# A change to a kernel

A Trainium2 kernel in Tile. Each change is traced through the code before it is run; then its result is given, and at the end why.

## The inputs

From the reference program:

~~~python
D_MODEL = 1024
BATCH = 1
SEQ = 1024
DEPTH = 2
N_MIXERS = 4
GROUP_W = D_MODEL // N_MIXERS
HEAD_DIM = 64
N_HEADS = GROUP_W // HEAD_DIM
NORM_EPS = 1e-6
RWKV_W_RANK = 32
RWKV_A_RANK = 32
RWKV_G_RANK = 64
RWKV_GN_EPS = 64e-5
SB_BLOCK = 128
ML_CHUNK = 64
ML_CONV = 4
GATE_CAP = 15.0
DSA_BLOCK = 128
IDX_HEADS = 4
IDX_DIM = 32
TOPK_MAX = 256
ROPE_THETA = 10000.0
N_GROUPS = 4
EXP_PER_GROUP = 8
N_EXPERTS = N_GROUPS * EXP_PER_GROUP
EXPERT_FF = D_MODEL // 2
TOP_IN_GROUP = 2
MOE_BLOCK = 128
A_SIZES = (GROUP_W, GROUP_W, GROUP_W, RWKV_W_RANK, RWKV_A_RANK, RWKV_G_RANK)
B_SIZES = (GROUP_W, GROUP_W, GROUP_W)
C_SIZES = (GROUP_W, GROUP_W, GROUP_W, GROUP_W, N_HEADS, N_HEADS)
D_SIZES = (GROUP_W, HEAD_DIM, HEAD_DIM, IDX_HEADS * IDX_DIM, IDX_DIM, IDX_HEADS)
A_COLS = sum(A_SIZES)
B_COLS = sum(B_SIZES)
C_COLS = sum(C_SIZES)
D_COLS = sum(D_SIZES)
P_TOTAL = A_COLS + B_COLS + C_COLS + D_COLS
kernel_name = "hymba_style_rwkv7_stickbreak_mlstm_dsa_hmoe"
~~~

The reference program's inputs, by name, type and shape:

~~~text
x: float32 [1, 1024, 1024]
c: float32 [1, 1024]
ada_w: float32 [2, 1024, 6144]
ada_b: float32 [2, 6144]
norm1_g: float32 [2, 1024]
norm2_g: float32 [2, 1024]
w_in: float32 [2, 1024, 3244]
rk_mu: float32 [2, 896]
rk_w0: float32 [2, 256]
rk_w2: float32 [2, 32, 256]
rk_a0: float32 [2, 256]
rk_a2: float32 [2, 32, 256]
rk_g2: float32 [2, 64, 256]
rk_kk: float32 [2, 256]
rk_ka: float32 [2, 256]
rk_rk: float32 [2, 256]
rk_ln_g: float32 [2, 256]
rk_ln_b: float32 [2, 256]
sb_norm_g: float32 [2, 256]
ml_conv_w: float32 [2, 4, 512]
ml_conv_b: float32 [2, 512]
ml_ig_b: float32 [2, 4]
ml_fg_b: float32 [2, 4]
ml_norm_g: float32 [2, 256]
ds_qn_g: float32 [2, 64]
ds_kn_g: float32 [2, 64]
ds_out_g: float32 [2, 256]
w_out: float32 [2, 1024, 1024]
moe_wg: float32 [2, 1024, 4]
moe_bg: float32 [2, 4]
moe_we: float32 [2, 1024, 32]
moe_be: float32 [2, 32]
moe_w1: float32 [2, 32, 1024, 512]
moe_w3: float32 [2, 32, 1024, 512]
moe_w2: float32 [2, 32, 512, 1024]
~~~

## The kernel

This version passes the check below. Parts that the changes do not touch are left out, as marked.

~~~python
import math
from contextlib import ExitStack
import numpy as np
import concourse.bass as bass
import concourse.tile as tile
from concourse import mybir
from concourse._compat import with_exitstack
F32 = mybir.dt.float32
F32R = mybir.dt.float32r
BF16 = mybir.dt.bfloat16
I32 = mybir.dt.int32
U32 = mybir.dt.uint32
# ... lines 13 to 18 left out
P = 128
S = 1024
D = 1024
NT = 8
L_LAYERS = 2
SLOT = 1056
NEG = -1.0e30
A0, B0, C0, D0 = 0, 896, 1664, 2696
# ... lines 27 to 30 left out
PARAM_ROWS = [("mu", 7), ("w0", 2), ("a0", 2), ("kk", 2), ("ka", 2), ("rk", 2), ("lng", 2), ("lnb", 2),
              ("sbg", 2), ("cw", 16), ("cb", 4), ("mlg", 2), ("dsg", 2), ("n1", 8), ("n2", 8)]
PARAM_OFF = {}
_o = 0
for _n, _k in PARAM_ROWS:
    PARAM_OFF[_n] = _o
# ... lines 37 to 74 left out
class K:
    def __init__(self, ctx, tc, nbig, nmed, consts_dram):
        self.tc, self.nc, self.n = tc, tc.nc, 0
        self.ctx = ctx
        self.bigp = ctx.enter_context(tc.tile_pool(name="big", bufs=nbig))
        self.medp = ctx.enter_context(tc.tile_pool(name="med", bufs=nmed))
        self.cp = ctx.enter_context(tc.tile_pool(name="cp", bufs=1))
# ... lines 82 to 96 left out
    def big(self, name, cols=SLOT, dt=F32):
        t = self.bigp.tile([P, cols], dt, tag="big", name=self.uid(name))
        return t
    def small(self, name, cols, bufs=2, dt=F32, parts=P):
        if cols > 160:
            return self.medp.tile([parts, cols], dt, tag="med", name=self.uid(name))
        return self.sp.tile([parts, cols], dt, tag=f"s_{name}", name=self.uid(name), bufs=bufs)
    def med(self, name, cols=512, dt=F32):
        return self.small(name, cols, dt=dt)
    def psum(self, tag, cols=512):
        return self.ps.tile([P, cols], F32, tag=tag, name=self.uid(tag), bufs=PSB[tag])
# ... lines 108 to 116 left out
    def tr(self, out, in_):
        n, o = in_.shape[0], in_.base_partition()
        self.pe += n / 1200
        return self.nc.tensor.transpose(out, in_, self.c("ident")[o:o + n, o:o + n])
# ... lines 121 to 136 left out
        V = self.nc.vector
        n = x.shape[1]
        t = self.small(f"nw{n}", n, bufs=4)
        V.tensor_scalar(x, x, eps, None, op0=ALU.add)
        self.act(out, x, AF.Ln)
        self.act(out, out, AF.Exp, scale=-0.5)
        V.tensor_tensor(t, out, out, op=ALU.mult)
        V.tensor_tensor(t, t, x, op=ALU.mult)
        V.tensor_scalar(t, t, -0.5, 1.5, op0=ALU.mult, op1=ALU.add)
        V.tensor_tensor(out, out, t, op=ALU.mult)
# ... lines 147 to 158 left out
    live = [[0.0, total, g] for g, total in streams]
    while live:
        s = min(live, key=lambda x: x[0] / x[1])
        before = k.pe
# ... lines 163 to 171 left out
def drain(gens):
    gens = list(gens)
    while gens:
        for g in list(gens):
            try:
                next(g)
            except StopIteration:
                gens.remove(g)
# ... lines 180 to 184 left out
class Rwkv:
    def __init__(self, k, pc, lw, rst, tk, l):
        self.k, self.pc, self.lw, self.rst = k, pc, lw, rst
# ... lines 188 to 216 left out
    def prep(self, ct, hf):
        k, nc, pc = self.k, self.k.nc, self.pc
        V, G = nc.vector, nc.gpsimd
# ... lines 220 to 242 left out
        G.tensor_scalar(ks, a, pc("ka", ct), pc("oka", ct), op0=ALU.mult, op1=ALU.add)
        V.tensor_tensor(ks, ks, kr, op=ALU.mult)
# ... lines 245 to 247 left out
        mid, fx, e0 = f[:, 0:8], f[:, 8:16], f[:, 24:25]
        V.tensor_copy(mid, c3[:, :, 31])
        V.tensor_tensor(c3, c3, mid.unsqueeze(2).to_broadcast([P, 8, 64]), op=ALU.subtract)
# ... lines 251 to 270 left out
        V.tensor_tensor(kn, kn, a, op=ALU.mult)
        V.tensor_tensor(kn, kn, cs, op=ALU.mult)
# ... lines 273 to 275 left out
        V.tensor_tensor(ks, ks, cs, op=ALU.mult)
# ... lines 277 to 279 left out
        V.tensor_tensor(bon, pb, v, op=ALU.mult)
# ... lines 281 to 283 left out
    def unit(self, ct, hf, nb):
        k, nc, j = self.k, self.k.nc, self.job[ct, hf]
        V, G = nc.vector, nc.gpsimd
        ts = slice(128 * nb, 128 * nb + 128)
        ar, be, ka, v, y = j["ar"][:, nb], j["be"], j["ka"], j["v"], self.y[ct, hf]
        pt = k.psum("pj").rearrange("p (x c) -> p x c", x=4)
        for i, src in enumerate((ar[:, 0, :], be[:, ts], ka[:, ts], v[:, ts])):
# ... lines 291 to 362 left out
        for c, py in zip(ch, pys):
# ... lines 364 to 377 left out
        if nb == 0 and hf:
            s1 = k.small("st", 64, bufs=4)
            V.tensor_scalar(s1, s, j["e0"], None, op0=ALU.mult)
            s = s1
        py = k.psum("b", 128)
        for c in range(2):
# ... lines 384 to 390 left out
            s1 = k.small("st", 64, bufs=4)
# ... lines 392 to 405 left out
    def out(self, ct, hf, part):
        k, pc, j = self.k, self.pc, self.job[ct, hf]
        t = slice(256 * part, 256 * part + 256)
        y, V = self.y[ct, hf][:, t], k.nc.vector
# ... lines 410 to 422 left out
        V.tensor_tensor(y, sq, pg, op=ALU.mult)
        self.done.add((ct, hf, part))
        yield
    def run(self, width=3):
        self.job = {}
        jobs = [(ct, hf) for hf in range(2) for ct in range(2)]
        yield from self.prep(*jobs[0])
        units = [(ct, 0, nb) for ct in range(2) for nb in range(4)] + [(ct, 1, nb) for nb in range(4) for ct in range(2)]
        ahead = {(0, 0, 1): jobs[1], (1, 0, 0): jobs[2], (1, 0, 2): jobs[3]}
        live, side = [], []
        while units or live or side:
            while units and len(live) < width and units[0][:2] in self.job and "bon" in self.job[units[0][:2]]:
                u = units.pop(0)
                live.append((u, self.unit(*u)))
                if u in ahead:
                    side.append(self.prep(*ahead[u]))
            for it in list(live):
                try:
                    next(it[1])
                    yield
                except StopIteration:
                    live.remove(it)
                    if it[0][2] % 2:
                        side.append(self.out(*it[0][:2], it[0][2] // 2))
            for g in list(side):
                try:
                    next(g)
                    yield
                except StopIteration:
                    side.remove(g)
def head_norm(k, y, g, extra=None, eps=None):
    V = k.nc.vector
# ... lines 455 to 462 left out
    V.scalar_tensor_tensor(y, y, g, sq, op0=ALU.mult, op1=ALU.mult)
class Stick:
    def __init__(self, k, pc):
        self.k, self.pc = k, pc
        self.qk, self.y, self.done = {}, {}, set()
    def unit(self, i, h, py):
        k, nc = self.k, self.k.nc
        V, G = nc.vector, nc.gpsimd
# ... lines 471 to 485 left out
        G.tensor_tensor(e[:, dg], e[:, dg], k.c("sl"), op=ALU.mult)
# ... lines 487 to 490 left out
        G.tensor_tensor(z[:, dg], z[:, dg], k.c("sl"), op=ALU.mult)
        yield
        at = e
        for o in range(0, kl, 512):
            n = min(512, kl - o)
            pt = k.psum("a", n)
            for b in range(n // 128):
                k.tr(pt[:, 128 * b:128 * b + 128], z[:, o + 128 * b:o + 128 * b + 128])
# ... lines 499 to 503 left out
    def run(self, tk, l):
        k = self.k
        groups = [(f, ct) for f in range(2) for ct in range(2)]
        self.load(tk, l, *groups[0])
        for g, (f, ct) in enumerate(groups):
            if g > 1:
                self.load(tk, l, f, ct)
            n = 4 * f + 4
            self.v = k.big("sv", 128 * n).rearrange("p (n c) -> p n c", n=n)
            k.nc.sync.dma_start(self.v, tk.pk[l][0:128 * n, 128 * ct:128 * ct + 128].rearrange("(n p) c -> p n c", p=P))
            y = self.y[ct, f] = k.med("yb")
            for i in range(4 * f, 4 * f + 4):
                if i == 2 and g == 0:
                    self.load(tk, l, *groups[1])
                py = k.psum("t", 128)
                gens = [self.unit(i, 2 * ct + h, py) for h in range(2)]
                while gens:
                    for n in list(gens):
                        try:
                            next(n)
                            yield
                        except StopIteration:
                            gens.remove(n)
                k.ev(y[:, 128 * (i % 4):128 * (i % 4) + 128], py)
            head_norm(k, y, self.pc("sbg", ct), eps=self.eps)
            self.done.add((ct, f))
            yield
    def load(self, tk, l, f, ct):
        k = self.k
        rows = lambda j, h, x: tk.rows(l, "b", 4 * x + j)[64 * h:64 * h + 64]
        dma = lambda t, src: k.nc.sync.dma_start(t.bitcast(F32), src)
# ... lines 535 to 549 left out
class Mlstm:
    def __init__(self, k, pc, gb, idb, mneg4, tk, l):
        self.k, self.pc, self.gb = k, pc, gb
# ... lines 553 to 555 left out
        self.gt = k.small("gates", 64, bufs=1)
    def take_t(self, j, h, ps):
        k, nc = self.k, self.k.nc
        V, G = nc.vector, nc.gpsimd
        x, a = k.med("cx", 515), k.med("ca")
        if h == 0:
            G.memset(x[:, 0:3], 0.0)
        else:
            G.tensor_copy(x[:, 0:3], self.x[:, 512:515])
        self.x = x
        k.act(x[:, 3:515], ps)
        w = lambda i: self.pc("cw", 4 * i + j)
        G.tensor_scalar(a, x[:, 3:515], w(3), self.pc("cb", j), op0=ALU.mult, op1=ALU.add)
# ... lines 569 to 578 left out
    def gates(self):
        k, nc = self.k, self.k.nc
        V = nc.vector
# ... lines 582 to 587 left out
        k.tr(pg[0:32, 0:128], g[:, 0:32])
        k.tr(pg[0:32, 128:256], g[:, 32:64])
# ... lines 590 to 594 left out
        V.tensor_tensor_scan(ml, lf, li, initial=NEG, op0=ALU.add, op1=ALU.max)
        yield
        pe = k.psum("b", 128)
        k.tr(pe[0:1, 0:32], b[:, 127:128])
        k.tr(pe[0:1, 32:64], ml[:, 127:128])
# ... lines 600 to 609 left out
        pc = k.psum("b", 128)
        k.mm(pc[0:32, 0:1], row[:, 64:96], one[0:1, 0:1])
        k.mm(pc[0:32, 1:2], row[:, 160:192], one[0:1, 0:1])
        k.mm(pc[:, 2:34], one[0:1, 0:128], row[:, 128:160])
        col = k.small("col", 2, bufs=1, parts=32)
        V.tensor_copy(col, pc[0:32, 0:2])
        self.sold = k.small("sold", 16, bufs=1).rearrange("p (j c) -> p j c", j=2)
        for q in range(2):
            hs = slice(64 * q, 64 * q + 64)
            V.tensor_copy(self.sold[hs], pc[hs, 2:34].rearrange("p (c j q) -> p q j c", j=2, q=2)[:, q])
        yield
        V.scalar_tensor_tensor(m, b, col[:, 0:1], ml, op0=ALU.add, op1=ALU.max)
        V.tensor_tensor(bm, b, m, op=ALU.subtract)
        self.bm = bm
        st = k.small("gst", 128, bufs=1)
# ... lines 625 to 628 left out
        pt = k.psum("b", 128)
        k.tr(pt, st)
        gc = k.small("gcol", 128, bufs=1)
# ... lines 632 to 635 left out
    def chunk(self, c):
        k, nc = self.k, self.k.nc
        V = nc.vector
# ... lines 639 to 646 left out
        w = k.small("mw", 512, bufs=2).rearrange("p (h t) -> p h t", h=4)
# ... lines 648 to 673 left out
        if c < 7:
            pt = k.psum("b", 256)
            for j in range(2):
                k.tr(pt[:, 128 * j:128 * j + 128], kk[j][:, ts])
            kw = k.small("kw", 256, bufs=2).rearrange("p (h c) -> p h c", h=4)
# ... lines 679 to 683 left out
            cn = k.small("mst", 130, bufs=2).rearrange("p (j c) -> p j c", j=2)
# ... lines 685 to 692 left out
    def finish(self, f):
        k, nc = self.k, self.k.nc
        V = nc.vector
        num = self.num[f].rearrange("p n h c -> p (n h) c")
        dd = k.small("dd", 64, bufs=2)
# ... lines 698 to 703 left out
        V.tensor_reduce(ms, sq, axis=AX.X, op=ALU.add)
        V.tensor_tensor(d, d, d, op=ALU.mult)
# ... lines 706 to 712 left out
        for j in range(2):
            pt = k.psum("a")
            for n in range(4):
                k.tr(pt[:, 128 * n:128 * n + 128], s4[:, n, j])
            self.y[j, f] = k.med("yc")
            k.act(self.y[j, f], pt, scale=self.pc("mlg", j))
# ... lines 719 to 731 left out
    def run(self):
        k = self.k
        yield from self.gates()
        self.num = [k.big("num", 1040).rearrange("p (n h c) -> p n h c", n=4, h=4) for _ in range(2)]
        for c in range(8):
            yield from self.chunk(c)
            if c % 4 == 2:
                self.so[c // 4] = self.tk.load_k(self.l, 512, c // 4)
            if c % 4 == 3:
                yield from self.finish(c // 4)
TOPK = 256
class Dsa:
    def __init__(self, k, pc, gain, rope, zero_dneg):
        self.k, self.pc, self.gain = k, pc, gain
        self.rope = rope
        self.zd = zero_dneg
        self.wi = k.small("dwi", 32, bufs=1)
        self.v = k.med("dv").rearrange("p (n c) -> p n c", n=8)
        self.ssum = k.small("dsum", 32, bufs=1)
    def rope_to(self, i, a, o, table, tmp):
        V = self.k.nc.vector
        n, f = a.shape[1], a.shape[2] // 2
        cos, sin = (self.rope[table][:, x, i, :] for x in range(2))
# ... lines 755 to 759 left out
        V.tensor_tensor(o, o, tmp, op=ALU.add)
    def norm_rope(self, i, ps, n, gain, o, x, sq):
        k, V = self.k, self.k.nc.vector
        k.act(x, ps.rearrange("p (h c) -> p h c", h=n))
        ms = k.small("dms", 8, bufs=2)
# ... lines 765 to 768 left out
        k.nc.gpsimd.tensor_tensor(x, x, gain, op=ALU.mult)
# ... lines 770 to 774 left out
    def i_later(self, i, ps):
        k = self.k
        V = k.nc.vector
        if i == 0:
            self.kh, self.kl, self.ki = (k.big(n, S, F32R) for n in ("dkh", "dkl", "dki"))
# ... lines 780 to 784 left out
        V.tensor_scalar(self.wi[:, 4 * i:4 * i + 4], ps[:, 288:292], 4 ** -0.5 * 32 ** -0.5, None, op0=ALU.mult)
        kx = k.med("dkx", 384)
        sk, xk = kx[:, 0:128], kx[:, 128:384].rearrange("p (h c) -> p h c", h=4)
        self.norm_rope(i, ps[:, 0:64], 1, self.gain[:, 4:5], xk[:, 0:1], xk[:, 2:3], xk[:, 3:4])
        V.tensor_copy(xk[:, 1], xk[:, 0])
        self.rope_to(i, y, yr[:, 0:5], 1, yr[:, 5:10])
        s = k.med("ds")
# ... lines 792 to 799 left out
        pt, p2 = k.psum("a"), k.psum("b", 256)
        for h in range(4):
            k.tr(pt[:, 128 * h:128 * h + 128], s[:, 128 * h:128 * h + 128])
        k.tr(p2[:, 0:128], sk)
        k.tr(p2[:, 128:256], kx[:, 128:256])
# ... lines 805 to 809 left out
    def q_later(self, i, ps):
        k = self.k
        x, xr = (k.med(n).rearrange("p (h c) -> p h c", h=8) for n in ("dx", "dxr"))
        self.norm_rope(i, ps, 4, self.gain[:, 0:4], xr[:, 0:4], x[:, 0:4], x[:, 4:8])
# ... lines 814 to 816 left out
        pt, st = k.psum("b"), k.med("dst", 512, F32R)
        for h in range(4):
            k.tr(pt[:, 128 * h:128 * h + 128], xd[:, h].rearrange("p d c -> p (d c)"))
# ... lines 820 to 823 left out
    def score(self, i):
        k, nc = self.k, self.k.nc
        V = nc.vector
        kl = 128 * (i + 1)
        acc = self.sc[i]
        for h in range(4):
            w = self.wi[:, 4 * i + h:4 * i + h + 1]
# ... lines 831 to 848 left out
    def search(self):
        k, nc = self.k, self.k.nc
        V = nc.vector
        tiles = [7, 4, 2, 6, 5, 3]
        t = k.small("dth", 54, bufs=1)
        cnt, sg, tt, k1, ml, thr, half_n = (t[:, 6 * i:6 * i + 6] for i in range(7))
        mi = k.small("dmi", 18, bufs=1, dt=I32)
# ... lines 856 to 866 left out
        def counts(keys, val, g):
            for j in range(3 * g, 3 * g + 3):
                i, v = tiles[j], val[:, j:j + 1]
                if j % 3 == 0:
                    k.act(ajunk[:, :width(i)], keys[i], AF.Sign, scale=-1.0, bias=v, accum_out=cnt[:, j:j + 1])
                else:
                    V.tensor_scalar(junk[j % 3 - 1][:, :width(i)], keys[i], v, None, op0=ALU.is_ge, op1=ALU.add,
                                    accum_out=cnt[:, j:j + 1])
# ... lines 875 to 883 left out
        def fix(g):
            s = slice(3 * g, 3 * g + 1)
            V.scalar_tensor_tensor(cnt[:, s], cnt[:, s], -0.5, half_n[:, s], op0=ALU.mult, op1=ALU.add)
        for i in tiles:
            k.act(key[i], half[i][:, :, 1])
        for j, i in enumerate(tiles):
            V.tensor_scalar(junk[1][:, :width(i)], key[i], 0.0, None, op0=ALU.is_ge, op1=ALU.add, accum_out=cnt[:, j:j + 1])
        V.tensor_scalar(sg, cnt, float(TOPK), 2.0, op0=ALU.is_ge, op1=ALU.mult)
# ... lines 892 to 895 left out
        def upper(g):
            s = slice(3 * g, 3 * g + 3)
            for bit in range(30, 14, -1):
# ... lines 899 to 906 left out
                V.scalar_tensor_tensor(tt[:, s], cnt[:, s], 0.5 - TOPK, sg[:, s], op0=ALU.add, op1=ALU.mult)
# ... lines 908 to 921 left out
        def lower(g):
            s = slice(3 * g, 3 * g + 3)
            for bit in range(15, -1, -1):
# ... lines 925 to 929 left out
                V.tensor_tensor(k1[:, s], cnt[:, s], tt[:, s], op=ALU.add)
# ... lines 931 to 938 left out
        V.tensor_tensor(m, m, li, op=ALU.bitwise_or)
        V.tensor_scalar(c, m, 0x7fffffff, None, op0=ALU.bitwise_and)
        V.tensor_scalar(k1, c, float(1 << 24), None, op0=ALU.is_ge)
        V.tensor_tensor(thr, m.bitcast(F32), k1, op=ALU.mult)
        self.neg = key
        for j, i in enumerate(tiles):
            n = width(i)
            s = self.sc[i][:, :n]
            V.tensor_scalar(key[i], s, thr[:, j:j + 1], None, op0=ALU.is_gt, op1=ALU.add, accum_out=cnt[:, j:j + 1])
            V.tensor_scalar(k1[:, j:j + 1], cnt[:, j:j + 1], -1.0, float(TOPK), op0=ALU.mult, op1=ALU.add)
# ... lines 949 to 955 left out
    def unit(self, i, h, py):
        k, nc = self.k, self.k.nc
        V = nc.vector
# ... lines 959 to 962 left out
        neg = self.neg[i] if i >= 2 else self.zd[:, 256 - kl:256]
        z = k.big("dz")
        mx = k.small("dmx", 2, bufs=4)
# ... lines 966 to 973 left out
        nb = k.small("dnb", 1, bufs=4)
# ... lines 975 to 977 left out
        at = k.big("dat")
        for o in range(0, kl, 512):
            n = min(512, kl - o)
            pt = k.psum("a", n)
            for b in range(n // 128):
                k.tr(pt[:, 128 * b:128 * b + 128], z[:, o + 128 * b:o + 128 * b + 128])
# ... lines 984 to 993 left out
    def run(self):
        k = self.k
        self.y, self.q = {}, {}
        groups = [(f, ct) for f in range(2) for ct in range(2)]
        self.load(*groups[0])
        for g, (f, ct) in enumerate(groups):
            y = self.y[ct, f] = k.med("yd")
            for i in range(4 * f, 4 * f + 4):
                if i % 4 == 2 and g < 3:
                    self.load(*groups[g + 1])
                py = k.psum("t", 128)
                gens = [self.unit(i, 2 * ct + h, py) for h in range(2)]
                while gens:
                    for n in list(gens):
                        try:
                            next(n)
                            yield
                        except StopIteration:
                            gens.remove(n)
                k.ev(y[:, 128 * (i % 4):128 * (i % 4) + 128], py)
            if ct:
                yield from self.finish(f)
    def finish(self, f):
        k = self.k
        ps = k.psum("b")
        for n in range(4):
            k.tr(ps[0:4, 128 * n:128 * n + 128], self.ssum[:, 4 * (4 * f + n):4 * (4 * f + n) + 4])
        s2 = k.med("ds2")[0:4]
        k.act(s2, ps[0:4], AF.Square, scale=1e-3)
        for ct in range(2):
            head_norm(k, self.y[ct, f], self.pc("dsg", ct), extra=(k.c("ep", 4)[:, 128 * ct:128 * ct + 128], s2), eps=0.0)
            yield
NE = 32
class Moe:
    def __init__(self, k, l, ins, xs, h2d, wr, rb):
        self.k, self.l, self.ins, self.xs, self.h2d = k, l, ins, xs, h2d
# ... lines 1030 to 1038 left out
        V = self.k.nc.vector
        V.tensor_tensor(key, eq, io, op=ALU.mult)
        V.tensor_reduce(mn, key, axis=AX.X, op=ALU.min)
        V.tensor_tensor(key, key, mn.unsqueeze(2).to_broadcast([P, NT, n]), op=ALU.is_equal)
        V.tensor_tensor(eq, eq, key, op=ALU.mult)
    def route(self):
        k, nc = self.k, self.k.nc
        V = nc.vector
# ... lines 1047 to 1051 left out
        G, E = self.lg[:, :, 0:4], self.lg[:, :, 4:36].rearrange("p n (g e) -> p n g e", g=4)
# ... lines 1053 to 1060 left out
        V.tensor_reduce(gm, G, axis=AX.X, op=ALU.max)
        V.tensor_tensor(dg, G, bc(gm, 4), op=ALU.subtract)
        k.act(ex, dg, AF.Exp)
        V.tensor_reduce(gs, ex, axis=AX.X, op=ALU.add)
        V.tensor_scalar(dg, dg, 0.0, None, op0=ALU.is_ge)
# ... lines 1066 to 1068 left out
        V.tensor_tensor(p4, E, dg.unsqueeze(3).to_broadcast([P, NT, 4, 8]), op=ALU.mult)
        es = take(64).rearrange("p (n e) -> p n e", n=NT)
        V.tensor_reduce(es, p4.rearrange("p n g e -> p n e g"), axis=AX.X, op=ALU.add)
        V.tensor_reduce(gm, es, axis=AX.X, op=ALU.max)
        V.tensor_tensor(es, es, bc(gm, 8), op=ALU.subtract)
# ... lines 1074 to 1077 left out
        V.tensor_reduce(gm, es, axis=AX.X, op=ALU.max)
        V.tensor_tensor(oh[0], es, bc(gm, 8), op=ALU.is_equal)
        self.first(oh[0], 8, key8, mn, iob)
        V.scalar_tensor_tensor(es, oh[0], -4.0, es, op0=ALU.mult, op1=ALU.add)
        V.tensor_reduce(v2, es, axis=AX.X, op=ALU.max)
        V.tensor_tensor(oh[1], es, bc(v2, 8), op=ALU.is_equal)
        self.first(oh[1], 8, key8, mn, iob)
        V.tensor_tensor(den, gm, v2, op=ALU.add)
        V.tensor_tensor(den, den, gs, op=ALU.mult)
        V.reciprocal(den, den)
        gate = [gm, v2]
        V.tensor_tensor(gm, gm, den, op=ALU.mult)
        V.tensor_tensor(v2, v2, den, op=ALU.mult)
# ... lines 1091 to 1096 left out
        V.tensor_tensor(sm, A[0], A[1], op=ALU.add)
# ... lines 1098 to 1106 left out
        self.cnt = pos[:, 8]
        T = k.big("rs", 1024).rearrange("p (n c x e) -> p n c x e", n=NT, c=2, x=2)
        pc = k.small("pc", 16).rearrange("p (c n) -> p c n", c=2)
        tid = k.c("tokid").rearrange("p (n c) -> p n c", c=2)
        tmp = prod[:, 768:1024].rearrange("p (n e) -> p n e", n=NT)
        for c in range(2):
# ... lines 1113 to 1115 left out
            V.tensor_reduce(pc[:, c, :], tmp, axis=AX.X, op=ALU.add)
        self.A, self.pcs = A, pc
        self.code = k.small("code", 32, bufs=1).rearrange("p (n c x) -> p n c x", n=NT, c=2)
# ... lines 1119 to 1123 left out
        for t in range(NT):
            for c in range(2):
                ohp = k.small("ohp", 128, bufs=3)
                V.tensor_scalar(ohp, k.c("iota"), pc[:, c, t:t + 1], None, op0=ALU.is_equal)
# ... lines 1128 to 1130 left out
    def slots(self, ps, n):
        k, V = self.k, self.k.nc.vector
# ... lines 1133 to 1140 left out
        V.tensor_scalar(gi, ci, 1, None, op0=ALU.logical_shift_right)
        V.tensor_copy(w, gi)
        V.tensor_scalar(em, code, 0.5, None, op0=ALU.is_lt)
        dummy = k.small("sdm", 1)
        V.tensor_scalar(dummy, k.c("tokid")[:, 0:1], 0.5, float(S) - 0.5, op0=ALU.mult, op1=ALU.add)
        V.scalar_tensor_tensor(w, em, dummy, w, op0=ALU.mult, op1=ALU.add)
        V.tensor_copy(si, w)
        return gi, si, gate
    def spill(self):
        k, V = self.k, self.k.nc.vector
# ... lines 1151 to 1153 left out
        V.tensor_scalar(rem, self.cnt, float(P), None, op0=ALU.is_gt)
        for b in range(2, NT):
            V.scalar_tensor_tensor(rem, self.cnt, float(P * b), rem, op0=ALU.is_gt, op1=ALU.add)
        V.tensor_tensor_scan(off, rem, rem, initial=0.0, op0=ALU.add, op1=ALU.bypass)
# ... lines 1158 to 1163 left out
        V.tensor_reduce(eb, m, axis=AX.X, op=ALU.add)
        V.tensor_scalar(eb, eb, 31.0, None, op0=ALU.min)
        V.tensor_copy(self.ti[:, 32:48], eb)
        V.tensor_tensor(off, off, rem, op=ALU.subtract)
# ... lines 1168 to 1171 left out
        pos, blk, of = pl[:, 0], pl[:, 1], pl[:, 2]
# ... lines 1173 to 1182 left out
        V.tensor_tensor(blk, blk, of, op=ALU.add)
        yield
        ps = k.psum("b", 32)
        for c in range(2):
# ... lines 1187 to 1191 left out
            for t in range(NT):
                oh = k.small("ohp", 128, bufs=3)
# ... lines 1194 to 1201 left out
    def overflow(self, gt2):
        k, nc, tc = self.k, self.k.nc, self.k.tc
        V = nc.vector
# ... lines 1205 to 1207 left out
        with tc.For_i(0, n, 1):
# ... lines 1209 to 1218 left out
            def load(_, w, q):
                if w < 2:
                    return (w1, w3)[w][bass.ds(e, 1), 256 * q:256 * q + 256, :].rearrange("o (a p) f -> p (o a) f", p=P)
                return w2[bass.ds(e, 1), 128 * q:128 * q + 128, :].rearrange("o p f -> p (o f)")
# ... lines 1223 to 1229 left out
            h = self.t_mid(self.up(x, lambda: early and [early.pop(0), early.pop(0)] or next_w(),
                                   lambda: w2s.extend(next_w() for _ in range(2))))
            self.after = None
            self.down(h, lambda: w2s.pop(0) if w2s else next_w(), ix[:, 1:2], gate, gt2)
# ... lines 1234 to 1238 left out
    def t_in(self, xg):
        k = self.k
        xh, xl = k.big("xh", 1024, F32R), k.big("xl", 1024, F32R)
        for q in range(2):
            pt = k.psum("a", 512)
            for j in range(4):
                k.tr(pt[:, 128 * j:128 * j + 128], xg[:, 512 * q + 128 * j:512 * q + 128 * j + 128])
            s = slice(512 * q, 512 * q + 512)
            self.split(xh[:, s], xl[:, s], pt)
        return xh, xl
    def up(self, x, next_w, before=None):
        k, V = self.k, self.k.nc.vector
# ... lines 1251 to 1271 left out
    def t_mid(self, h):
        k = self.k
        pt = k.psum("b", 512)
        for j in range(4):
            k.tr(pt[:, 128 * j:128 * j + 128], h[:, 128 * j:128 * j + 128])
        hh, hl = k.small("hh", 512, dt=F32R), k.small("hl", 512, dt=F32R)
        self.split(hh, hl, pt)
        return hh, hl
    def down(self, h, next_w, si, gate, gt2):
        k, V = self.k, self.k.nc.vector
        hh, hl = h
        py = [k.psum("t", 512) for _ in range(2)]
# ... lines 1284 to 1290 left out
        for n in range(2):
            ns = slice(512 * n, 512 * n + 512)
            V.scalar_tensor_tensor(yo[:, ns], py[n], gate, gt2[:, ns], op0=ALU.mult, op1=ALU.mult)
        k.nc.gpsimd.indirect_dma_start(out=self.xs, out_offset=bass.IndirectOffsetOnAxis(ap=si.bitcast(U32), axis=0),
                                       in_=yo, in_offset=None, compute_op=ALU.add)
    def stream(self, keys, load, ahead):
        k, nc = self.k, self.k.nc
        raws = []
        def fetch():
            if keys:
                e, w, q = keys.pop(0)
                raw = k.big("wr", 1024)
                dst = raw.rearrange("p (a f) -> p a f", a=2) if w < 2 else raw
                nc.sync.dma_start(dst, load(e, w, q))
                raws.append((w, raw))
        for _ in range(ahead):
            fetch()
        def next_w():
            fetch()
            w, raw = raws.pop(0)
            self.nsplit += 1
            out = []
            for a in range(2):
                wh, wl = k.med("wh", 512, F32R), k.med("wl", 512, F32R)
                r = raw[:, 512 * a:512 * a + 512]
# ... lines 1316 to 1324 left out
            return out
        return next_w
    def split(self, hi, lo, src):
        k = self.k
        a = k.act(hi, src)
# ... lines 1330 to 1336 stand in the diff
            if w < 2:
                return (w1, w3)[w][e, 256 * q:256 * q + 256, :].rearrange("(a p) f -> p a f", p=P)
            return w2[e, 128 * q:128 * q + 128, :]
        up = lambda e: [(e, w, q) for q in range(4) for w in range(2)]
        down = lambda e: [(e, 2, q) for q in range(4)]
        keys = up(0)
        for e in range(1, NE):
            keys += up(e) + down(e - 1)
        keys += down(NE - 1)
        next_w = self.stream(keys, load, 9)
        col = lambda t, e: t[:, e:e + 1]
        xg = {e: self.gather(col(self.gi, e)) for e in range(2)}
        x = {0: self.t_in(xg.pop(0))}
        h = {}
        sp = self.spill()
        yield
# ... lines 1353 to 1358 stand in the diff
                up_h = self.up(x.pop(e), next_w)
            if e + 1 < NE:
                x[e + 1] = self.t_in(xg.pop(e + 1))
            if e:
                self.down(h.pop(e - 1), next_w, col(self.si, e - 1), col(self.gate, e - 1), gt2)
            if e < NE:
                h[e] = self.t_mid(up_h)
            yield
        k.mark(f"over{l}")
        self.overflow(gt2)
NBIG, NMED = 23, 38
AHEAD = 6.0
NAMES = ["x", "c", "ada_w", "ada_b", "norm1_g", "norm2_g", "w_in", "rk_mu", "rk_w0", "rk_w2", "rk_a0", "rk_a2", "rk_g2",
# ... lines 1372 to 1374 left out
PARAM_IN = {"mu": "rk_mu", "w0": "rk_w0", "a0": "rk_a0", "kk": "rk_kk", "ka": "rk_ka", "rk": "rk_rk", "lng": "rk_ln_g",
            "lnb": "rk_ln_b", "sbg": "sb_norm_g", "cw": "ml_conv_w", "cb": "ml_conv_b", "mlg": "ml_norm_g",
            "dsg": "ds_out_g", "n1": "norm1_g", "n2": "norm2_g"}
PT = {"a": 0, "gd": 768, "sg": 896, "aa": 1152, "b": 1408, "c": 2432, "d": 2944}
PT_ROWS = 3456
class Trunk:
    def __init__(self, ctx, tc, ins, out):
        self.tc, self.nc, self.ins, self.out = tc, tc.nc, ins, out
        self.k = K(ctx, tc, NBIG, NMED, ins["consts"])
        self.dp = ctx.enter_context(tc.tile_pool(name="dp", bufs=1, space=DRAM))
        dt = lambda n, s: self.dp.tile(s, F32, name=n)
        self.modd = [dt(f"modd{l}", [6 * D]) for l in range(2)]
        self.xs = [dt("xs0", [S + P, D]), out[0]]
        self.h2d = [dt(f"h2d{l}", [S, D]) for l in range(2)]
        self.pt = [dt(f"pt{l}", [PT_ROWS, S]) for l in range(2)]
        self.pk = [dt(f"pk{l}", [S, 768]) for l in range(2)]
        self.setup()
# ... lines 1392 to 1408 stand in the diff
        k.act(cs[:, 0:8], pt[:, 0:8], AF.Sigmoid)
        V.tensor_tensor(cs[:, 8:16], cs[:, 0:8], pt[:, 0:8], op=ALU.mult)
# ... lines 1411 to 1426 stand in the diff
        self.rst = cp.tile([P, S], BF16, name="rst")
        G.memset(self.rst, 1.0)
        self.one = cp.tile([P, P], F32, name="one")
        G.memset(self.one, 1.0)
        G.memset(self.rst.rearrange("p (c l) -> p c l", l=64)[:, :, 0], 0.0)
        self.idb = cp.tile([P, P], BF16, name="idb")
        V.tensor_copy(self.idb, k.c("ident"))
        self.mneg4 = cp.tile([P, 4, P], BF16, name="mneg4")
        V.tensor_copy(self.mneg4, k.c("mneg").unsqueeze(1).to_broadcast([P, 4, P]))
# ... lines 1436 to 1441 stand in the diff
            nc.gpsimd.dma_start(self.xs[l][S:S + P, :], z)
    def small_weights(self, l):
        nc, ins = self.nc, self.ins
        tile_of = lambda n, c: self.k.cp.tile([P, c], F32, tag=n, name=f"{n}{l}")
        self.lw = tile_of("lw", 256)
        for a, b, n in ((0, 32, "rk_w2"), (32, 64, "rk_a2"), (64, 128, "rk_g2")):
            nc.scalar.dma_start(self.lw[a:b], ins[n][l])
        g = tile_of("gain", 320)
        nc.scalar.dma_start(g[:, 0:64], ins["ds_qn_g"][l].partition_broadcast(P))
        nc.scalar.dma_start(g[:, 256:320], ins["ds_kn_g"][l].partition_broadcast(P))
        for h in range(1, 4):
            nc.gpsimd.tensor_scalar(g[:, 64 * h:64 * h + 64], g[:, 0:64], 1.0, None, op0=ALU.mult)
        self.gain = g.rearrange("p (h c) -> p h c", h=5)
        self.gb = tile_of("gb", 8)
        nc.scalar.dma_start(self.gb[:, 0:4], ins["ml_ig_b"][l].partition_broadcast(P))
        nc.scalar.dma_start(self.gb[:, 4:8], ins["ml_fg_b"][l].partition_broadcast(P))
        self.wr = tile_of("wr", 288).rearrange("p (k e) -> p k e", k=8)
        nc.scalar.dma_start(self.wr[:, :, 0:4], ins["moe_wg"][l].rearrange("(k p) e -> p k e", p=P))
        nc.scalar.dma_start(self.wr[:, :, 4:36], ins["moe_we"][l].rearrange("(k p) e -> p k e", p=P))
        self.rb = tile_of("rb", 36)
        nc.scalar.dma_start(self.rb[:, 0:4], ins["moe_bg"][l].partition_broadcast(P))
        nc.scalar.dma_start(self.rb[:, 4:36], ins["moe_be"][l].partition_broadcast(P))
    def pc(self, l):
        def get(n, j):
            if n == "omu":
                return self.drv[:, l, j:j + 1]
            if n == "oka":
                return self.drv[:, l, 7 + j:8 + j]
            o = 64 * l + PARAM_OFF[n] + j
            return self.prm[:, o:o + 1]
# ... lines 1472 to 1474 left out
        V = nc.vector
# ... lines 1476 to 1491 left out
            V.tensor_tensor(m, p, ab, op=ALU.add)
            nc.sync.dma_start(self.modd[l][c0:c0 + 2048].rearrange("(a f) -> a f", a=4), m[0:P:32, :])
            yield
    def mod(self, l, i):
        t = self.k.big("mod", 1024)
# ... lines 1497 to 1504 stand in the diff
        k, V = self.k, self.nc.vector
        ms = k.small("nms", 2, bufs=4)
# ... lines 1507 to 1529 stand in the diff
        ahead = normed(0)
        for g in range(4):
            ht, ahead = ahead, normed(g + 1) if g < 3 else None
            for j0 in range(0, 8, 2):
                p = k.psum("a").rearrange("p (j t) -> p j t", j=2)
                for j in range(2):
                    for i in range(2):
                        c = 128 * (j0 + j)
                        k.tr(p[:, j, 128 * i:128 * i + 128], ht[i][:, c:c + 128])
                for j in range(2):
                    hi, lo = (self.part(x, j0 + j, 256 * g, 256) for x in (self.hh, self.hl))
                    b = sh[:, j0 + j:j0 + j + 1]
                    k.act(hi, p[:, j], AF.Identity, bias=b)
                    nc.vector.scalar_tensor_tensor(lo, p[:, j], b, hi.bitcast(F32), op0=ALU.add, op1=ALU.subtract)
            yield
    def part(self, h, j, t0, n):
        return h[j][0][:, t0:t0 + n] if len(h[j]) == 1 else h[j][t0 // 512][:, t0 % 512:t0 % 512 + n]
    def fetch(self, l, c0, n):
        k, raws = self.k, []
        for k0 in range(0, 8, 528 // n):
            m = min(528 // n, 8 - k0)
            raw = k.med("wr", m * n)
            self.nc.sync.dma_start(raw.rearrange("p (a c) -> p a c", c=n),
                                   self.ins["w_in"][l, 128 * k0:128 * (k0 + m), c0:c0 + n].rearrange("(a p) c -> p a c", p=P))
            raws.append(raw)
        return raws
    def split(self, raws, n, eng):
        k, out = self.k, []
        for raw in raws:
            hi, lo = k.med("wh", raw.shape[1], F32R), k.med("wl", raw.shape[1], F32R)
            k.act(hi, raw)
            eng.tensor_tensor(lo, raw, hi.bitcast(F32), op=ALU.subtract)
            out += [(hi[:, i:i + n], lo[:, i:i + n]) for i in range(0, raw.shape[1], n)]
        return out
# ... lines 1564 to 1593 left out
    def proj_i(self, d, w):
        later = []
        for i in range(8):
            p = self.k.psum("pj", 292)
            self.tok_mm(p, i, w)
            later.append(d.take_i(i, p))
            if i % 2:
                for _ in range(2):
                    if len(later) > 2:
                        next(later.pop(0), None)
                yield
        for t in later:
            next(t, None)
            yield
    def proj_q(self, d, m, w):
        later = []
        for i in range(8):
# ... lines 1611 to 1614 left out
            if i > 1:
                next(later.pop(0), None)
# ... lines 1617 to 1620 left out
    def proj_rest(self, l, jobs):
        eng = lambda i: self.nc.gpsimd if i < 9 else self.nc.vector
        raws = [self.fetch(l, *j[:2]) for j in jobs[:2]]
        w = [self.split(raws[0], jobs[0][1], eng(0))]
        for i, (c0, n, f) in enumerate(jobs):
            if i + 2 < len(jobs):
                raws.append(self.fetch(l, *jobs[i + 2][:2]))
            if i + 1 < len(jobs):
                w.append(self.split(raws[i + 1], jobs[i + 1][1], eng(i + 1)))
# ... lines 1630 to 1635 left out
    def load_t(self, l, name, i):
        t = self.k.big("ld", S)
# ... lines 1638 to 1641 left out
    def load_k(self, l, col, f):
        t = self.k.big("ld", 1024).rearrange("p (n c) -> p n c", n=4)
        self.nc.sync.dma_start(t, self.pk[l][512 * f:512 * f + 512, col:col + 256].rearrange("(n p) c -> p n c", p=P))
        return t
    def layer(self, l):
# ... lines 1647 to 1662 stand in the diff
            hi, lo = k.med("sth", 512, F32R), k.med("stl", 512, F32R)
            scale = 0.125 if j < 2 else 1.0
            k.act(hi, ps, scale=scale)
            nc.vector.scalar_tensor_tensor(lo, ps, scale, hi.bitcast(F32), op0=ALU.mult, op1=ALU.subtract)
            for x, st in enumerate((hi, lo)):
# ... lines 1668 to 1672 left out
        jobs = (bq[:1] + by_k(B0 + 512, 0, AF.Copy) + [(D0 - 8, 264, lambda w: self.proj_q(ds, ml, w))]
# ... lines 1674 to 1679 left out
        def select():
            yield from ds.scores()
            yield from ds.search()
            yield from ds.run()
        k.mark(f"select{l}")
        weave(k, (self.proj_rest(l, jobs), 257), (select(), 244))
        sb = Stick(k, pc)
        sb.eps = self.eps[:, 0:1]
        both = lambda y, c: [y[c, 0], y.get((c, 1))]
        x0 = self.ins["x"][0] if l == 0 else self.xs[l - 1][0:S]
        ys, gt1 = {}, []
        moe = Moe(k, l, ins, self.xs[l], self.h2d[l], self.wr, self.rb)
        moe.ones = self.one
        def rest():
            ys[6], ys[7] = (both(ds.y, c) for c in range(2))
            ml.load(self, l)
            yield from ml.run()
            ys[4], ys[5] = (both(ml.y, c) for c in range(2))
            yield from sb.run(self, l)
        def outs():
# ... lines 1700 to 1703 left out
            yield from self.w_part(l, (4, 5), (0, 1), ys, self.xs[l], gt1[0])
# ... lines 1705 to 1707 left out
            yield from self.w_part(l, (2, 3), (0,), ys, self.xs[l], gt1[0])
            yield from done(rw, 0, 1)
            ys[0], ys[1] = (both(rw.y, ct) for ct in range(2))
            yield from self.w_part(l, (0, 1), (0,), ys, self.xs[l], gt1[0])
            m2 = self.mods2(l)
            later = []
            for i in range(4):
                later.append(self.norm2(l, i, self.tokens_x(l, i), m2, moe))
                next(later[-1])
                yield AHEAD
                if i:
                    yield from later.pop(0)
            yield from done(sb, 1)
            ys[2], ys[3] = (both(sb.y, ct) for ct in range(2))
            yield from self.w_part(l, (2, 3), (1,), ys, self.xs[l], gt1[0])
            w = [self.w_cols(l, (0, 1), n, gt1[0]) for n in range(2)]
            for part in range(2):
# ... lines 1725 to 1727 left out
                for i in (4 + 2 * part, 5 + 2 * part):
# ... lines 1729 to 1731 left out
                    nc.sync.dma_start(self.xs[l][128 * i:128 * i + 128, :], xt)
                    later.append(self.norm2(l, i, xt, m2, moe))
                    next(later[-1])
                    yield AHEAD
                    if len(later) > 1:
                        yield from later.pop(0)
            for g in later:
                yield from g
        def mods():
            if l == 0:
                yield from self.ada(0, [1])
            gt1.append(self.mod(l, 2))
            if l == 0:
                yield from self.ada(0, [2])
                yield from self.ada(1, [0, 1, 2])
        k.mark(f"mix{l}")
        weave(k, (rw.run(), 260), (rest(), 130), (mods(), 250 if l == 0 else 1), (outs(), 140))
        k.mark(f"route{l}")
# ... lines 1750 to 1756 stand in the diff
        for j0 in range(js[0], js[-1] + 1, 2):
            hi, lo = k.big("woh", 1024, F32R), k.big("wol", 1024, F32R)
            for j in range(2):
                c, raw = slice(512 * j, 512 * j + 512), k.med("wo")
                nc.sync.dma_start(raw, self.ins["w_out"][l, 128 * (j0 + j):128 * (j0 + j) + 128, ns])
                nc.gpsimd.tensor_tensor(raw, raw, gt1[:, ns], op=ALU.mult)
                k.act(hi[:, c], raw)
                nc.vector.tensor_tensor(lo[:, c], raw, hi[:, c].bitcast(F32), op=ALU.subtract)
# ... lines 1765 to 1785 left out
    def w_part(self, l, js, fs, ys, src, gt1):
# ... lines 1787 to 1790 left out
        tiles = [i for f in fs for i in range(4 * f, 4 * f + 4)]
        for n in range(2):
            ns = slice(512 * n, 512 * n + 512)
            for i in tiles:
                t = slice(128 * i, 128 * i + 128)
                x = k.med("xp")
                nc.sync.dma_start(x, src[t, ns])
                self.w_add(x, i, w[n], y)
                nc.sync.dma_start(self.xs[l][t, ns], x)
# ... lines 1800 to 1802 left out
    def mods2(self, l):
        return self.scale_of(l, 4, "norm2_g"), self.mod(l, 3)
    def norm2(self, l, i, xt, m2, moe):
# ... lines 1806 to 1813 left out
        for q in range(2):
            p = k.psum("a")
            for j in range(4):
                k.tr(p[:, 128 * j:128 * j + 128], h[:, 512 * q + 128 * j:512 * q + 128 * j + 128])
            k.act(hT[:, 512 * q:512 * q + 512], p)
        moe.logits(i, hT)
        yield
    def tokens_x(self, l, i):
        x = self.k.big("x", 1024)
        self.k.nc.sync.dma_start(x, self.xs[l][128 * i:128 * i + 128, :])
# ... lines 1824 to 1829 stand in the diff
def trunk_kernel(ctx, tc, ins, out):
    Trunk(ctx, tc, ins, out).run()
def kernel(**inputs):
    import concourse.bacc as bacc
    from concourse.bass_utils import run_bass_kernel_spmd
    nc = bacc.Bacc("TRN2", target_bir_lowering=False, num_devices=1)
    host = {n: np.ascontiguousarray(inputs[n]) for n in NAMES}
    host["consts"], host["rope"] = CONSTS, rope_table()
    arrays, ins = {}, {}
    for n, a in host.items():
        arrays[f"in_{n}_dram"] = a
        ins[n] = nc.dram_tensor(f"in_{n}_dram", a.shape, mybir.dt.from_np(a.dtype), kind="ExternalInput").ap()
    out = nc.dram_tensor("out_0_dram", (1, S + P, D), F32, kind="ExternalOutput").ap()
# ... lines 1843 to 1845 left out
    return np.ascontiguousarray(r.results[0]["out_0_dram"][:, :S])
~~~

## The check

Each version is built for the chip and then run in the instruction-level simulator with its race detector on. The run must end, and the outputs must be finite and agree with the reference within bounds. A version can fail by a data race, a semaphore race, a deadlock, NaN or inf, wrong values, a read of memory that it has not written, or a refusal by the build. The simulator fills memory that was never written with NaN and refuses most reads of bytes that still belong to an earlier tile. Tile gives a tile its slot at its first write; tiles of one tag take their slots in the order in which the code first writes them, while other ready work may be reordered; a deadlock over slots is found when the kernel is built.

## Change 1, to the kernel above

~~~diff
--- before.py
+++ after.py
@@ -1330,7 +1330,7 @@
         d = k.nc.vector.tensor_tensor(lo, src, hi.bitcast(F32), op=ALU.subtract)
         self.last = [getattr(i, "ins", i) for i in (a, d)]
     nsplit, after = 0, None
-    def run(self, gt2):
+    def run(self, gt2, mid):
         k, l = self.k, self.l
         w1, w3, w2 = (self.ins[n][l] for n in ("moe_w1", "moe_w3", "moe_w2"))
         def load(e, w, q):
@@ -1353,6 +1353,8 @@
         for e in range(NE + 1):
             if e > 3:
                 next(sp, None)
+            if e == 26 and mid:
+                mid()
             if e + 2 < NE:
                 xg[e + 2] = self.gather(col(self.gi, e + 2))
             if e < NE:
@@ -1392,17 +1394,9 @@
     def setup(self):
         k, nc, ins = self.k, self.nc, self.ins
         V, G, cp = nc.vector, nc.gpsimd, k.cp
-        raw = k.big("prow", 128)
-        G.memset(raw, 0.0)
         cr = k.big("crow", 128)
         G.memset(cr, 0.0)
         nc.scalar.dma_start(cr[0:8], ins["c"].rearrange("o (n p) -> (o n) p", p=P))
-        for l in range(L_LAYERS):
-            for n, cnt in PARAM_ROWS:
-                src = ins[PARAM_IN[n]][l]
-                src = src.rearrange("t (n p) -> (t n) p", p=P) if n == "cw" else src.rearrange("(n p) -> n p", p=P)
-                o = 64 * l + PARAM_OFF[n]
-                nc.scalar.dma_start(raw[o:o + cnt], src)
         pt = k.psum("b", 128)
         k.tr(pt, cr)
         cs = k.small("cs", 16, bufs=1)
@@ -1411,16 +1405,6 @@
         self.cz = cp.tile([P, 8, 32], F32, name="cz")
         G.memset(self.cz, 0.0)
         V.tensor_copy(self.cz[:, :, 0], cs[:, 8:16])
-        pt = k.psum("b", 128)
-        k.tr(pt, raw)
-        self.prm = cp.tile([P, 128], F32, name="prm")
-        V.tensor_copy(self.prm, pt)
-        self.drv = cp.tile([P, 2, 10], F32, name="drv")
-        for l in range(2):
-            o = 64 * l
-            V.tensor_scalar(self.drv[:, l, 0:7], self.prm[:, o:o + 7], -1.0, 1.0, op0=ALU.mult, op1=ALU.add)
-            o += PARAM_OFF["ka"]
-            V.tensor_scalar(self.drv[:, l, 7:9], self.prm[:, o:o + 2], -1.0, 1.0, op0=ALU.mult, op1=ALU.add)
         self.eps = cp.tile([P, 2], F32, name="eps")
         G.memset(self.eps[:, 0:1], 1e-6)
         G.memset(self.eps[:, 1:2], 64e-5)
@@ -1436,6 +1420,27 @@
         self.zd = cp.tile([P, 256], F32, name="zd")
         G.memset(self.zd[:, 0:128], 0.0)
         V.tensor_copy(self.zd[:, 128:256], k.c("dneg"))
+    def params(self):
+        k, nc, ins = self.k, self.nc, self.ins
+        V, G, cp = nc.vector, nc.gpsimd, k.cp
+        raw = k.big("prow", 128)
+        G.memset(raw, 0.0)
+        for l in range(L_LAYERS):
+            for n, cnt in PARAM_ROWS:
+                src = ins[PARAM_IN[n]][l]
+                src = src.rearrange("t (n p) -> (t n) p", p=P) if n == "cw" else src.rearrange("(n p) -> n p", p=P)
+                o = 64 * l + PARAM_OFF[n]
+                nc.scalar.dma_start(raw[o:o + cnt], src)
+        pt = k.psum("b", 128)
+        k.tr(pt, raw)
+        self.prm = cp.tile([P, 128], F32, name="prm")
+        V.tensor_copy(self.prm, pt)
+        self.drv = cp.tile([P, 2, 10], F32, name="drv")
+        for l in range(2):
+            o = 64 * l
+            V.tensor_scalar(self.drv[:, l, 0:7], self.prm[:, o:o + 7], -1.0, 1.0, op0=ALU.mult, op1=ALU.add)
+            o += PARAM_OFF["ka"]
+            V.tensor_scalar(self.drv[:, l, 7:9], self.prm[:, o:o + 2], -1.0, 1.0, op0=ALU.mult, op1=ALU.add)
         z = k.big("zero", 1024)
         G.memset(z, 0.0)
         for l in range(2):
@@ -1497,8 +1502,9 @@
         self.nc.sync.dma_start(t, self.modd[l][D * i:D * i + D].partition_broadcast(P))
         return t
     def scale_of(self, l, i, g):
-        s, b = self.mod(l, i), self.k.big("ng", 1024)
+        b = self.k.big("ng", 1024)
         self.nc.sync.dma_start(b, self.ins[g][l].partition_broadcast(P))
+        s = self.mod(l, i)
         self.nc.vector.scalar_tensor_tensor(s, s, 1.0, b, op0=ALU.add, op1=ALU.mult)
         return s
     def norm(self, x, s, h):
@@ -1507,23 +1513,35 @@
         k.act(h, x, AF.Square, scale=1.0 / 32, accum_out=ms[:, 0:1])
         k.rsqrt(ms[:, 1:2], ms[:, 0:1], 1e-6)
         V.scalar_tensor_tensor(h, x, ms[:, 1:2], s, op0=ALU.mult, op1=ALU.mult)
-    def hidden(self, l):
+    def x_tile(self, l, i):
+        x = self.k.big("x", 1024)
+        src = self.ins["x"][0] if l == 0 else self.xs[l - 1][0:S]
+        self.nc.sync.dma_start(x, src[128 * i:128 * i + 128, :])
+        return x
+    def head(self, l):
         k, nc = self.k, self.nc
-        s1 = self.scale_of(l, 1, "norm1_g")
+        self.wi = self.split(self.fetch(l, D0 + 256, 292), 292, nc.gpsimd)
+        self.rope = [k.med("rope"), k.med("rope", 256)]
+        nc.sync.dma_start(self.rope[0], self.ins["rope"][:, 0:512])
+        nc.sync.dma_start(self.rope[1], self.ins["rope"][:, 512:768])
+        self.x = [self.x_tile(l, i) for i in range(4)] if l == 0 else []
+        self.small_weights(l)
+        self.s1 = self.scale_of(l, 1, "norm1_g")
         row = k.small("shr", 128, bufs=1, parts=8)
         nc.sync.dma_start(row, self.modd[l][0:D].rearrange("(n p) -> n p", p=P))
         p = k.psum("b", 8)
         k.tr(p, row)
-        sh = k.small("shc", 8, bufs=1)
-        nc.vector.tensor_copy(sh, p)
-        src = self.ins["x"][0] if l == 0 else self.xs[l - 1][0:S]
+        self.sh = k.small("shc", 8, bufs=1)
+        nc.vector.tensor_copy(self.sh, p)
+    def hidden(self, l):
+        k, nc = self.k, self.nc
+        s1, sh = self.s1, self.sh
         self.hh, self.hl = ([[k.big(n, S, F32R)] if j < 5 else [k.med(n, 512, F32R) for _ in range(2)] for j in range(8)]
                             for n in ("hh", "hl"))
         def normed(g):
             ht = []
             for i in range(2 * g, 2 * g + 2):
-                x, h = k.big("x", 1024), k.big("h", 1024)
-                nc.sync.dma_start(x, src[128 * i:128 * i + 128, :])
+                x, h = self.x.pop(0) if self.x else self.x_tile(l, i), k.big("h", 1024)
                 self.norm(x, s1, h)
                 ht.append(h)
             return ht
@@ -1647,16 +1665,11 @@
         k, nc, ins = self.k, self.nc, self.ins
         pc = self.pc(l)
         k.mark(f"hidden{l}")
-        self.small_weights(l)
-        wi = self.split(self.fetch(l, D0 + 256, 292), 292, nc.gpsimd)
         ml = Mlstm(k, pc, self.gb, self.idb, self.mneg4.rearrange("p h t -> p (h t)"), self, l)
         ml.idb_one = self.one
-        rope = [k.med("rope"), k.med("rope", 256)]
-        nc.sync.dma_start(rope[0], ins["rope"][:, 0:512])
-        nc.sync.dma_start(rope[1], ins["rope"][:, 512:768])
-        ds = Dsa(k, pc, self.gain, [r.rearrange("p (x n c) -> p x n c", x=2, n=8) for r in rope], self.zd)
+        ds = Dsa(k, pc, self.gain, [r.rearrange("p (x n c) -> p x n c", x=2, n=8) for r in self.rope], self.zd)
         ds.rows = lambda h: self.rows(l, "d", h)
-        drain([self.hidden(l), self.proj_i(ds, wi)])
+        drain([self.hidden(l), self.proj_i(ds, self.wi)])
         rw = Rwkv(k, pc, self.lw, self.rst, self, l)
         rw.eps = self.eps[:, 1:2]
         def take_b(j, h, ps):
@@ -1750,7 +1763,7 @@
         drain([moe.route()])
         k.mark(f"moe{l}")
         gt2 = self.mod(l, 5)
-        drain([moe.run(gt2)])
+        drain([moe.run(gt2, (lambda: self.head(l + 1)) if l + 1 < L_LAYERS else None)])
     def w_cols(self, l, js, n, gt1):
         k, nc, w = self.k, self.k.nc, {}
         ns = slice(512 * n, 512 * n + 512)
@@ -1824,6 +1837,8 @@
         return x
     def run(self):
         drain([self.ada(0, [0])])
+        self.head(0)
+        self.params()
         for l in range(L_LAYERS):
             self.layer(l)
 @with_exitstack
~~~

### Trace

1. Hunks in order.
- `Moe.run` gains `mid` and calls it at `e == 26`. Pools "big", "med", `cp`, `sp`, PSUM "b".
- `setup` loses `raw`, the parameter DMAs, `prm` and `drv`.
- New `params` holds those and takes over `z` with its stores to `xs[l][S:S + P]`.
- `scale_of` writes `b` before `s`. Tag "big".
- New `x_tile`. New `head` holds `wi`, `rope`, four `x` tiles for l = 0, `small_weights`, `s1`, `row`, `sh`.
- `hidden` reads `self.s1` and `self.sh`; `normed` pops `self.x`.
- `layer` reads `self.rope` and `self.wi`, and passes `head(l + 1)` as `mid`.
- `Trunk.run` calls `ada(0, [0])`, `head(0)`, `params()`, then the layers.
No semaphore is written by hand, and no operand changes engine or memory.

2. Is `prm` or `drv` read before `params()`? Readers go through `pc(l).get`, which looks up `self.prm` at call time inside `layer`. `head` reads `modd`, `ins` and its own tiles, never `pc`. The printed lines of `ada` read `p` and `ab`; lines 1476 to 1491 are left out. `self.params()` precedes `self.layer(0)`, which closes this for every printed reader. `raw` is still cleared by `G.memset(raw, 0.0)` before the row DMAs, so the transpose reads written bytes.

3. Does the zero store still precede its readers? `xs[l][S:S + P]` is the target of dummy rows in `down`'s `indirect_dma_start(out=self.xs, ..., compute_op=ALU.add)`. The store is traced in `params`, before layer 0. Both touch the same DRAM tensor, and Tile derives the wait from trace order. The store moved only past `ada(0, [0])` and `head(0)`, neither of which writes or scatters into `xs`.

4. Are the `modd` bytes written before `head` reads them? `head(l)` reads `mod(l, 1)`, elements 1024 to 2047, and `modd[l][0:D]`. `ada` stores `modd[l][c0:c0 + 2048]`, so chunk 0 covers 0 to 2047 if `c0` is 0 there. That line is left out. For l = 0, `drain([self.ada(0, [0])])` is the line before `self.head(0)`. For l = 1, `ada(1, [0, 1, 2])` runs in `mods()` of layer 0, and that weave finishes before `moe.run`.

5. Does `head(1)` read the residual too early? At `e == 26` the experts still scatter into `xs[0]`. The line `self.x = [...] if l == 0 else []` gives an empty list for l = 1. `normed` then calls `x_tile(1, i)` in `hidden(1)`, traced after `self.overflow(gt2)`. The early read does not occur.

6. The `x` indices for l = 0. The list holds tiles 0 to 3. `normed(0)` pops 0 and 1. At g = 0 `normed(1)` pops 2 and 3. `normed(2)` finds the list empty and loads 4 and 5, and at g = 2 `normed(3)` loads 6 and 7. The expression parses as `(pop if self.x else x_tile), k.big("h")`. Each index gets its own rows.

7. Single-slot `cp` tags: `lw`, `gain`, `gb`, `wr`, `rb`, pool `bufs=1`. `small_weights(1)` is now traced during layer 0's expert loop. The new tile of each tag needs the old one released. Does anything traced later read an old one? `lw`, `gain` and `gb` belong to `Rwkv`, `Dsa` and `Mlstm`, all finished in the weaves. `wr` and `rb` are the router weights, and `moe.logits(i, hT)` is called in `norm2`, before `route`. The printed lines of `spill`, `slots`, `down` and `overflow` do not name them, and parts of those are left out. The layer 0 objects hold their own references, so rebinding `self.wr` changes nothing for them. `shr` (bufs=1) was last read in `head(0)`, `shc` (bufs=1) in `hidden(0)`.

8. Neighbours on the engines at `e == 26`. The ScalarE queue gains the `small_weights` DMAs and the `k.act(hi, raw)` of `split`. GpSimd gains the subtractions and the `gain` copies between gathers and scatters. The copies read `g[:, 0:64]` after its DMA and write columns 64 to 255 of the same partitions. PSUM "b" for `k.tr(p, row)` is read at once by `tensor_copy(self.sh, p)`. At that point the last `t_mid` tile in "b" has been split, although `spill` may hold `ps = k.psum("b", 32)` across yields. `spill` has been stepped at e = 4 to 26, 23 times, against printed loops of 2 × 8; where its yields behind `ps = k.psum("b", 32)` stand is left out. `Moe.after` and `last` are untouched, because `head` uses `Trunk.split`.

9. "med" slots, 38 in all. In `fetch`, `528 // 292 = 1`, so there are 8 raws of 292 columns and 16 split tiles. With `rope`, 18 tiles stay held from `head` to `proj_i`, and 20 remain. The raws are traced before the splits, so the peak is about 8 raws plus the growing pairs, at most 24, beside the live `h[25]` pair. In the expert loop each `next_w` takes 4 tiles, and `h[e-1]` with `h[e]` takes up to 4. Inside the `For_i` of `overflow` the printed lines hold `w2s` (two `next_w`, 8 tiles), the `hh`, `hl` pair, and one current `next_w` (4), which is 14. The size of `early` is left out; two more entries would give 18 if they are split pairs alive alongside `w2s`. The `before` hook suggests `w2s` fills late in `up`, after `early` is popped, but lines 1251 to 1271 are missing. The printed count is 18 + 14 = 32 of 38.

10. "big" slots, 23 in all. During experts 26 to 32: 9 or 10 weight raws, 2 or 3 `xg`, up to 4 `xh`/`xl`, `gt2`, `yo`, possibly `up_h` and the route tiles, about 20. Then `s1` is held, and `b` lives briefly, which gives about 22. By e = 26 and after, gathers stop at `e + 2 < NE` and `keys` runs out, so pressure falls towards the end. In `hidden(0)`: `s1`, four `x`, and `hh`/`hl` with 10 big tiles. `ht` and `ahead` hold 4 `h` and at most 4 `x`, for 1 + 10 + 4 + 4 = 19. Each `x` is released by `norm`'s last `scalar_tensor_tensor`. In `params`, `raw` and `z` add 2 to the 5 held, for 7.

11. `scale_of` order. `b` gets its DMA, `s` gets its DMA, and then `scalar_tensor_tensor(s, s, 1.0, b, ...)` reads both. The values are unchanged. The old code wrote `s` first and `b` second. Two slots are needed either way, in `mods2` too.

12. Weighing. No printed line gives a stale read, a wrong index or an unordered access. The riskiest new access is the early read for layer 1, closed by `if l == 0 else []`. Next come the single-slot `cp` rewrites, whose printed readers all precede `e == 26`. The open risk is a slot deadlock: 18 "med" tiles and one "big" tile are held through `overflow`, and the big count sits near 23 with parts left out. The printed counts fit, so the forecast is a pass, with a deadlock at build as the likeliest alternative.

Verdict before the run: it passes the check (chance of passing: 66 in 100).

### Result

The version deadlocked.

~~~text
DeadlockException: Deadlock detected!
Tile wh4654_18840 (needed by I-18791, BassTileLoopBlock from kernel.py::1208) is waiting for a slot of tag 'med' of pool 'med' (bufs=38); only 20 of that tag's slots are held (by ovg2504_12012, ovx2503_12011, rope4182_17315, rope4183_17316, wh4166_17283, wh4168_17287, wh4170_17291, wh4172_17295, wh4174_17299, wh4176_17303, wh4178_17307, wh4180_17311, wl4167_17284, wl4169_17288, wl4171_17292, wl4173_17296, wl4175_17300, wl4177_17304, wl4179_17308, wl4181_17312), but this control-flow block can't start until as many are free as its body uses.
If the tiles on a line above must be live at the same time, raise bufs= for their tag or give some of them another tag.
  line 1858, in kernel: with tile.TileContext(nc) as tc:
~~~

## Trying a fix

The message says that the `For_i` of `overflow` waits until as many "med" slots are free as its body uses. The pool has 38 and 20 are held: `ovg` and `ovx`, two `rope` tiles, eight `wh` and eight `wl`. `fetch` makes 8 raws because `528 // 292` is 1, `split` makes 8 pairs, and `rope` adds 2, so `head(1)` at `e == 26` supplies 18 of the 20. Their readers stand in layer 1, behind the loop, so they cannot be released. Only 18 slots stay free, where 36 likely did before. Calling all of `head(l + 1)` from `mid` set it off. A repair can write these 18 tiles after `overflow`. Layer 0 has no such loop ahead of its readers and keeps them early; the remaining part of `head(1)` holds no "med" tile.

~~~diff
--- before.py
+++ after.py
@@ -1519,5 +1519,5 @@
         self.nc.sync.dma_start(x, src[128 * i:128 * i + 128, :])
         return x
-    def head(self, l):
+    def wide(self, l):
         k, nc = self.k, self.nc
         self.wi = self.split(self.fetch(l, D0 + 256, 292), 292, nc.gpsimd)
@@ -1525,4 +1525,8 @@
         nc.sync.dma_start(self.rope[0], self.ins["rope"][:, 0:512])
         nc.sync.dma_start(self.rope[1], self.ins["rope"][:, 512:768])
+    def head(self, l):
+        k, nc = self.k, self.nc
+        if l == 0:
+            self.wide(l)
         self.x = [self.x_tile(l, i) for i in range(4)] if l == 0 else []
         self.small_weights(l)
@@ -1666,4 +1670,6 @@
         pc = self.pc(l)
         k.mark(f"hidden{l}")
+        if l:
+            self.wide(l)
         ml = Mlstm(k, pc, self.gb, self.idb, self.mneg4.rearrange("p h t -> p (h t)"), self, l)
         ml.idb_one = self.one
~~~

At the loop only `ovg` and `ovx` of the 20 named tiles remain held, so 36 "med" slots are free, as likely in the passing version. Layer 1 writes its pairs and `rope` just before `hidden(1)`, near their old place. The gain and router weights, `s1` and `sh` still come early. The remaining risk is `s1`, one of 23 "big" slots held through the same loop, whose body's need rests partly on left-out lines; the message names no "big" shortage. Chance of passing: 80 in 100.

The patched version passed the check.

The pass confirms that freeing the 18 "med" slots lets the loop start, and that `s1` may stay held in "big" through it; the body's exact count stays unknown, and the patched version was not run on a chip. The patch cures the fault for the check. It gives up the early `wi` and `rope` work for layer 1, while layer 0 keeps it. Calling all of `head(l + 1)` after `moe.run` would also keep the 18 tiles out of the loop's way, but it would give up the early gain and router weights, `s1` and `sh` as well.

## Why change 1 failed

The deciding rule, as the message puts it, is that the control-flow block can't start until as many slots of the tag are free as its body uses, by a count that is not shown. Tiles whose last readers stand behind the block and wait for it cannot give up their slots to let it start. In the original kernel `wi` and `rope` were created in `layer`, after the previous layer's `overflow`, so they held nothing across that loop.

On a chip. The build stops while the instructions are being ordered, so no program exists and nothing reaches a chip.

The trace in hindsight. Step 9 reached the right pool and counted the 18 held tiles correctly, then closed with "The printed count is 18 + 14 = 32 of 38". Its 14 for the loop body was a peak of live tiles taken from the printed lines alone, and it was too low: by the message, the body uses more than 18. Whether the excess comes from the lines left out or from how Tile counts a body's use is not shown.

The printed calls gave warning. An expert takes 8 `up` keys and 4 `down` keys, and each `next_w` makes 4 "med" tiles, so the body likely creates at least 48 of them plus `hh` and `hl`. That cannot mean one slot for each of 50 or more tiles, since the tag has 38 slots and the original kernel builds.

The step's own case of 18, against the 20 it left free, was set aside on "suggests". It also left out two "med" tiles, `ovg` and `ovx`, which by the message are still held at the loop's entry. Step 12's "The printed counts fit" rested on a partial count with 6 slots of margin. Its other worry, the one "big" tile held through `overflow`, did no harm: the patched version still holds it there and passed.

To carry over. When a change moves tile writes ahead of a `tc.For_i` block while their readers stay behind it and wait for it, subtract those tiles, and all others held at the block's entry that its body does not use, from the tag's `bufs` and compare the remainder with what the loop body uses of that tag, at most `bufs`, since the block needs slots for that many before it starts.
